# A change to a kernel

A Trainium2 kernel in Tile. Each change is traced through the code before it is run; then its result is given, and at the end why.

## The inputs

From the reference program:

~~~python
D_MODEL = 1024
BATCH = 1
SEQ = 2048
DEPTH = 1
DEC_BATCH = 8
DEC_SEQ = 16
PAST_LEN = 2048
CHUNK = 64
RET_HEADS = 4
RET_DK = 128
RET_DV = 128
RET_THETA = 10000.0
RET_W = RET_HEADS * RET_DV
SWA_HEADS = 8
SWA_KV_HEADS = 2
SWA_HD = 64
SWA_REP = SWA_HEADS // SWA_KV_HEADS
SWA_WINDOW = 128
SWA_NB = SWA_WINDOW // CHUNK
SWA_ROT_DIM = SWA_HD // 4
SWA_THETA = 500000.0
SWA_W = SWA_HEADS * SWA_HD
MIX_W = RET_W + SWA_W
D_FF = 4 * D_MODEL
PROJ_SPLITS = (RET_HEADS * RET_DK, RET_HEADS * RET_DK, RET_W, RET_W, SWA_W, SWA_KV_HEADS * SWA_HD, SWA_KV_HEADS * SWA_HD)
PROJ_OFFSETS = tuple(int(o) for o in np.cumsum(PROJ_SPLITS)[:-1])
PROJ_W = int(sum(PROJ_SPLITS))
ALPHA = (2.0 * DEPTH) ** 0.25
BETA = (8.0 * DEPTH) ** -0.25
LN_EPS = 1e-5
GN_EPS = 1e-5
NEG_INF = -1e30
kernel_name = "hybrid_retention_swa_streaming_step"
_drawn_inputs = setup_inputs
def setup_inputs(seed: int = 0) -> dict:
    key = jax.random.key(seed)
    ks = jax.random.split(key, 16)
    win = min(SWA_WINDOW, PAST_LEN)
    f32 = jnp.float32
    return {
        "x_prompt": jax.random.normal(ks[0], (BATCH, SEQ, D_MODEL), f32),
        "x_sample": jax.random.normal(ks[1], (DEC_BATCH, DEC_SEQ, D_MODEL), f32),
        "cache_swa_k": jax.random.normal(ks[2], (DEPTH, DEC_BATCH, win, SWA_KV_HEADS, SWA_HD), f32),
        "cache_swa_v": jax.random.normal(ks[3], (DEPTH, DEC_BATCH, win, SWA_KV_HEADS, SWA_HD), f32),
        "state_ret": 0.5 * jax.random.normal(ks[4], (DEPTH, DEC_BATCH, RET_HEADS, RET_DK, RET_DV), f32),
        "w_in": jax.random.normal(ks[5], (DEPTH, D_MODEL, PROJ_W), f32) * D_MODEL ** -0.5,
        "ret_gn_w": 1.0 + 0.02 * jax.random.normal(ks[6], (DEPTH, RET_W), f32),
        "swa_sinks": 0.5 * jax.random.normal(ks[7], (DEPTH, SWA_HEADS), f32),
        "w_out": jax.random.normal(ks[8], (DEPTH, MIX_W, D_MODEL), f32) * (MIX_W ** -0.5) * BETA,
        "ln1_w": 1.0 + 0.02 * jax.random.normal(ks[9], (DEPTH, D_MODEL), f32),
        "ln1_b": 0.02 * jax.random.normal(ks[10], (DEPTH, D_MODEL), f32),
        "w_up": jax.random.normal(ks[11], (DEPTH, D_MODEL, D_FF), f32) * D_MODEL ** -0.5,
        "w_down": jax.random.normal(ks[12], (DEPTH, D_FF, D_MODEL), f32) * (D_FF ** -0.5) * BETA,
        "ln2_w": 1.0 + 0.02 * jax.random.normal(ks[13], (DEPTH, D_MODEL), f32),
        "ln2_b": 0.02 * jax.random.normal(ks[14], (DEPTH, D_MODEL), f32),
    }
def setup_inputs(seed=0):
    import zlib
    import numpy as np
    out = dict(_drawn_inputs(seed))
    spreads = {}
    factors = {'ret_gn_w': 23.077,
     'swa_sinks': 64.0,
     'ln1_w': 2.733,
     'ln1_b': 2.766,
     'ln2_w': 7.536,
     'ln2_b': 7.888,
     'cache_swa_k': 2.799}
    for name, (base, spread) in spreads.items():
        noise = np.random.default_rng([zlib.crc32(name.encode()), seed]).standard_normal(out[name].shape)
        drawn = base * np.exp(spread * noise) if base else spread * noise
        out[name] = __import__('jax').numpy.asarray(drawn.astype(out[name].dtype))
    for name, factor in factors.items():
        out[name] = (out[name] * factor).astype(out[name].dtype)
    return out
~~~

## The kernel

This version passes the check below. Parts that the changes do not touch are left out, as marked.

~~~python
import math
from contextlib import ExitStack
import concourse.bass as bass
import concourse.tile as tile
from concourse import mybir
from concourse._compat import with_exitstack
F32 = mybir.dt.float32
F32R = mybir.dt.float32r
AF = mybir.ActivationFunctionType
ALU = mybir.AluOpType
AX = mybir.AxisListType
P = 128
DM = 1024
KT = 8
NT = 17
SAMPLE = 16
RH = 4
DK = 128
FB = 32
FG = 2
ALPHA = 2.0 ** 0.25
# ... lines 22 to 28 stand in the diff
C_SM = 24
C_TRI = 32
C_BTRI = C_TRI + P
# ... lines 32 to 35 left out
    return math.exp(math.log1p(-(2.0 ** (-5.0 - h))) * e)
MARGIN = 0.3
WARM = 3
# ... lines 39 to 44 stand in the diff
        self.free = {"PE": 0.0, "ACT": 0.0, "DVE": 0.0, "POOL": 0.0, "SP": 0.0, "DMA": 0.0}
        self.wr, self.rd, self.fence = {}, {}, {}
        self.tasks, self.seq, self.clock, self.inside = [], 0, 0.0, False
# ... lines 48 to 51 left out
    def region(ap):
# ... lines 53 to 56 left out
        st = max(1, dims[0][0])
# ... lines 58 to 73 left out
    def ready(self, *aps, eng="PE"):
        out = 0.0
        for ap in aps:
            name, reg = self.region(ap)
            if name:
                out = max(out, self.latest(self.wr, name, reg, eng), self.fence.get(name, 0.0))
        return out
    def soon(self, *aps):
        return self.ready(*aps) + MARGIN
# ... lines 83 to 107 left out
    def last(self, name):
        return max([t for tab in (self.wr, self.rd) for t, _ in tab.get(name, {}).values()] + [0.0])
    def add(self, gen):
        self.seq += 1
        t = [self.now, self.seq, gen, False]
        self.tasks.append(t)
        self.step(t)
        return t
# ... lines 116 to 129 left out
    def until(self, cond):
        n = 0
        while not cond():
# ... lines 133 to 136 left out
            assert n < 20000, "the tasks wait for each other"
@with_exitstack
def tile_layer(ctx: ExitStack, tc: tile.TileContext, A: dict, O: dict):
    nc = tc.nc
    cpool = ctx.enter_context(tc.tile_pool(name="cpool", bufs=1))
    sb = ctx.enter_context(tc.tile_pool(name="sb", bufs=1))
    dpool = ctx.enter_context(tc.tile_pool(name="dpool", bufs=1, space=bass.MemoryType.DRAM))
    psp = ctx.enter_context(tc.tile_pool(name="psp", bufs=1, space=bass.MemoryType.PSUM))
    ctx.enter_context(tc.manual_schedule())
    S = Sched()
# ... lines 147 to 153 left out
    def room(tag, n=1):
        return live[tag] + n <= CAP[tag]
    def take(tag, shape, dt=F32):
        if not room(tag):
            assert not S.inside, f"no room in {tag}"
            S.until(lambda: room(tag))
        live[tag] += 1
        cnt[0] += 1
        t = (psp if tag in PS else sb).tile(shape, dt, tag=tag, bufs=CAP[tag], name=f"{tag}_{ph[0]}_{cnt[0]}")
        name = t.tensor.name if hasattr(t, "tensor") else t.name
        tag_of[name] = tag
        S.fence[name] = min(freed[tag])
        freed[tag].remove(S.fence[name])
        return t
    lent, spare_blocks = [], []
# ... lines 169 to 178 left out
    def drop(*tiles):
        for t in tiles:
            name = t.tensor.name if hasattr(t, "tensor") else t.name
            mine = [u for u in lent if u.tensor.name == name]
            if mine:
                i = (t.offset % DM) // 512
                spare_blocks.append(mine[0][:, 512 * i:512 * i + 512])
                continue
            tag = tag_of.pop(name)
            live[tag] -= 1
            freed[tag].append(S.last(name) + S.ALIEN)
            for tab in (S.wr, S.rd):
                tab.pop(name, None)
    def wait_room(tag, n=1):
        while not room(tag, n):
            yield S.now + 0.3
    def tiny(n, tag="tiny"):
        cnt[0] += 1
        return sb.tile([P, n], F32, tag=tag, bufs=36 if tag == "tiny" else 6, name=f"{tag}_{ph[0]}_{cnt[0]}")
# ... lines 198 to 204 left out
    def matmul(out, lhsT, rhs, start, stop, again=False):
        n = size(rhs)
        cost = max(0.110, n * 0.4167e-3 + 0.0135) if rhs.dtype == F32R else max(0.12, n * 1.67e-3)
        if lhsT.shape[0] == 64 or out.shape[0] == 64:
            cost *= 0.55
        S.run("PE", lambda: nc.tensor.matmul(out, lhsT, rhs, start=start, stop=stop, skip_group_check=again),
              [out], [lhsT, rhs], cost)
    def transpose(out, in_):
        S.run("PE", lambda: nc.tensor.transpose(out, in_, ident), [out], [in_], 0.110)
    def act(out, in_, func, scale=1.0, bias=None, accum=None):
        kw = {"scale": scale}
        if bias is not None:
            kw["bias"] = bias
        if accum is not None:
            kw["accum_out"] = accum
        n = len(aps(scale, bias, accum))
        S.run("ACT", lambda: nc.scalar.activation(out, in_, func, **kw), aps(out, accum), aps(in_, scale, bias),
              0.06 + 0.83e-3 * size(out) + 0.09 * n)
# ... lines 223 to 228 left out
    def copy(out, in_):
        n = size(out)
        ta = S.start_of("ACT", [out], [in_]) + 0.06 + 0.83e-3 * n
        tv = S.start_of("DVE", [out], [in_]) + dcost(out) + 0.3
        (acopy if ta <= tv else vcopy)(out, in_)
# ... lines 234 to 243 left out
    def affine(out, in_, w, b):
        n = size(out)
        ta = S.start_of("ACT", [out], [in_]) + 0.24 + 0.83e-3 * n
        tv = S.start_of("DVE", [out], [in_]) + dcost(out) + 0.3
        if ta <= tv:
            act(out, in_, AF.Identity, scale=w, bias=b)
        else:
            vts(out, in_, w, b, ALU.mult, ALU.add)
# ... lines 252 to 280 left out
    lnT = cpool.tile([P, 16], F32, name="lnT")
# ... lines 282 to 286 left out
    at = [0] * RH
# ... lines 288 to 295 left out
    NF = FB // FG
    LEFT = ("11", "S3", "S2", "S1", "12", "S4", "22")
    kept = [[dpool.tile([P, DM], F32, name=f"kept_{j}_{i}") for i in range(7)] for j in range(NF)]
    kept_d = [[dpool.tile([P, DM], F32, name=f"keptd_{j}_{i}") for i in range(7)] for j in range(max(STR))]
    DOWN = ("11", "S3", "S2", "S1", "22", "12", "S4")
    UP = ("11", "12", "S3", "S2", "S1", "S4", "22")
    LEFT_LOOP = ("11", "S3", "S2", "S1", "12", "S4", "22")
    SIDE = ((0, "11"), (0, "12"), (0, "S2"), (0, "S3"), (0, "S1"), (1, "11"), (0, "S4"), (0, "22"), (1, "12"),
            (1, "S2"), (1, "S3"), (1, "S1"), (1, "S4"), (1, "22"))
    ENDING = ((0, "S1"), (1, "11"), (0, "S4"), (1, "12"), (1, "S2"), (0, "22"), (1, "S1"), (1, "S3"), (1, "S4"),
              (1, "22"))
    def plan(gi):
        out = [("U", 0, "11"), ("U", 0, "12"), ("U", 1, "11"), ("U", 1, "12"), ("U", 2, "11"), ("U", 2, "12"),
               ("U", 0, "S3"), ("U", 0, "S2"),
# ... lines 310 to 319 stand in the diff
        return out
    def left_order(j, made):
        if j == 0:
# ... lines 323 to 325 left out
    wseq = []
    for gi in range(len(GROUPS)):
        wseq += [("raw", (gi, "kv", p), A["wskv"][p]) for p in range(2)]
        wseq += [("raw", (gi, "sq", p), A["wsq"][p]) for p in range(4)]
        wseq += [("raw", (gi, "ret", h, p), A["wret"][h, p]) for h in range(RH) for p in range(4)]
        wseq += [("raw", (gi, "out", nh, p), A["wout"][nh, p]) for nh in range(2) for p in range(4)]
        if gi:
# ... lines 333 to 340 stand in the diff
            made = gi == 0 and j > 0
            up_[j] = [("up", (gi, "up", f), A["wup"][f]) for f in range(2 * j, 2 * j + 2)] if made else []
            up_[j] += [("op", (gi, "op") + jo, None) for jo in left_order(j, made)]
        dn_ = [[("raw", (gi, "dn", f), A["wdn"][f]) for f in range(fg * FG, fg * FG + FG)] for fg in range(NF)]
        wseq += up_[0]
        for j in range(2, NF):
            wseq += dn_[j - 2] + up_[j]
        wseq += dn_[NF - 2] + dn_[NF - 1]
    raws, pieces = {}, {}
    halves = {key[1:]: dpool.tile([2, P, DM], F32, name="halves_" + "_".join(map(str, key[1:])))
              for kind, key, src in wseq
              if kind == "raw" and key[0] == 0 and (key[1] != "dn" or key[2] >= 2 * min(STR[1:]))}
    def weight_loader():
        for kind, key, src in wseq:
# ... lines 355 to 371 left out
    def weight_splitter():
        temps = {}
        for kind, key, src in wseq:
# ... lines 375 to 402 left out
            for i in range(n):
                sl = slice(i * DM // n, (i + 1) * DM // n)
# ... lines 405 to 415 left out
    def first_operands():
        for j in range(2):
# ... lines 418 to 423 left out
            todo = [("11", a11, None), ("12", a12, None), ("S3", None, (a11, a21, ALU.subtract)), ("22", a22, None),
# ... lines 425 to 448 left out
    def right_operands():
# ... lines 450 to 464 left out
        def save(j, o, w):
            yield S.ready(w, eng="SP") - 0.3
            dma(kept_d[j][DOWN.index(o)], w.bitcast(F32))
# ... lines 468 to 473 left out
        for j in range(max(STR)):
            while ph[0] == "0mlp":
                yield S.now + 1.0
            if tag == "raw" and (j == EARLY or late[0]):
# ... lines 478 to 484 stand in the diff
            held[0] -= 2 * (tag == "w")
            for i, t in enumerate(src):
                dma(t, A["wdn"][2 * j + i])
# ... lines 488 to 507 left out
        yield S.ready(h, l, eng="SP") - 0.3
# ... lines 509 to 511 left out
        gi, what, j, o = key
# ... lines 513 to 526 left out
        yield S.ready(r0, r1, eng="DVE")
# ... lines 528 to 543 left out
        yield S.ready(src, eng="ACT")
# ... lines 545 to 551 left out
        yield S.ready(w, eng="SP") - 0.3
# ... lines 553 to 555 left out
    def idle(eng="DVE", slack=SLACK):
# ... lines 557 to 568 left out
        if key in stores:
            finish(stores.pop(key))
        if key in owner:
# ... lines 572 to 574 left out
    xraws, xblocks, xcount, xissued = {}, {}, {}, set()
    xlist = [(gi, b) for gi, tiles in enumerate(GROUPS) for b in range((len(tiles) + 2) // 3)]
    def x_part(gi, b, p):
        w = P * len(GROUPS[gi][3 * b:3 * b + 3])
        off = (sum(len(g) for g in GROUPS[:gi]) + 3 * b) * P * DM
# ... lines 580 to 587 stand in the diff
        xraws[gi, b, p] = r
        xissued.add((gi, b, p))
    def x_first():
# ... lines 591 to 595 left out
    def x_loader():
        for gi, b in xlist[1:]:
            while open_x[0] < gi:
# ... lines 599 to 603 left out
        for gi, b in xlist:
# ... lines 605 to 621 left out
        for kk in range(2):
            drop(*xblocks.pop((gi, b, kk)))
    open_x = [0]
    def mm3(ps, lh, ll, rh, rl, first, last, again=False):
# ... lines 626 to 635 left out
        yield S.ready(t, eng="POOL")
        gtt(r, t, mhalf, ALU.pow)
        yield S.ready(r, eng="DVE") - 0.3
# ... lines 639 to 641 left out
        yield S.ready(sums, eng="DVE")
# ... lines 643 to 650 left out
        yield S.ready(v, eng="DVE")
# ... lines 652 to 672 left out
    def load_last_ln():
        wb = [[take("y", [P, 512]) for _ in range(2)] for _ in range(2)]
        for i in range(2):
            for nh in range(2):
                dma(wb[i][nh], A["ln"][2 + i][512 * nh:512 * nh + 512].partition_broadcast(P))
        return wb
# ... lines 679 to 688 left out
    def kv_task(t, si, ps, kTall, vall):
# ... lines 690 to 696 left out
        yield S.ready(krf, eng="DVE")
        rope_small(kr, 2, t, kb[:, P:2 * P])
        if t >= NT - 2:
            nm = "p" if t == NT - 2 else "s"
# ... lines 701 to 704 left out
        yield from wait_room("rt")
        tp = take("rt", [P, P])
# ... lines 707 to 710 left out
    def sq_task(t, ps, qT):
        yield from wait_room("u3")
        qs = take("u3", [P, 8, 64])
        qf = qs.rearrange("p h d -> p (h d)")
        act(qf, ps, AF.Copy, scale=0.125)
        drop(ps)
        yield S.ready(qf, eng="DVE")
        yield from wait_room("xT")
        qb = take("xT", [P, 256])
        rope_small(qs, 8, t, qb)
        drop(qb)
        yield S.soon(qf)
        yield from wait_room("rt")
        tp = take("rt", [P, 4, P])
        for j in range(4):
            transpose(tp[:, j, :], qf[:, P * j:P * j + P])
        drop(qs)
        nb = 8 if t == SAMPLE else 2
        copy(qT.rearrange("p (c j t) -> p c j t", c=nb, j=4), tp.rearrange("p j (c t) -> p c j t", c=nb))
# ... lines 730 to 772 stand in the diff
                vtt(den[:, cs], den[:, cs], es[:, cs], ALU.add)
                vrecip(rec[:, cs], den[:, cs])
                for g in range(2):
                    r = rec[:, 4 * c + 2 * g:4 * c + 2 * g + 2].unsqueeze(2).broadcast_to([P, 2, hi - lo])
                    vtt(pb[g][:, :, sl], pb[g][:, :, sl], r, ALU.mult)
            yield S.soon(*pb)
            while not (room("sw", 2) and room("u3", 2)):
                yield S.now + 0.3
            ph_, pts = take("sw", [P, 2, 2 * P]), [take("u3", [P, 3, 2 * P]) for g in range(2)]
            hq = P if t > 0 else 64
            for hp in range(2):
                for g in range(2):
                    transpose(ph_[0:hq, g, P * hp:P * hp + P], pb[g][:, hp, P:P + hq])
            for g in range(2):
                while not room("sw"):
                    yield S.now + 0.3
                pt = take("sw", [P, 2, 2 * P])
                for c in range(2):
                    for hp in range(2):
                        if whole[c] is not None:
                            transpose(pt[:, c, P * hp:P * hp + P], pb[g][:, hp, 256 * c:256 * c + P])
                drop(pb[g])
                c0 = 0 if t > 0 else 1
                copy(pts[g][:, c0:2, :], pt[:, c0:2, :])
                copy(pts[g][0:hq, 2, :], ph_[0:hq, g, :])
# ... lines 798 to 819 stand in the diff
        qT = qTs[ti]
        for hb in range(2):
            yield from wait_room("u3", 5)
            kt, cv, vn = take("u3", [P, 4, 144]), take("u3", [P, 4, P]), take("u3", [32, 4, P])
            dma(kt[:, :, 0:128], A["ck"][4 * hb:4 * hb + 4].rearrange("b p k -> p b k"))
            dma(cv, A["cv"][4 * hb:4 * hb + 4].rearrange("b k f -> k b f"))
            ks = si * P + 64 * hb
            vcopy(kt[:, :, 128:144], kTall[:, ks:ks + 64].rearrange("p (b t) -> p b t", b=4))
            gzero(vn)
            yield S.ready(vn, eng="SP")
            for i in range(4):
                b = 4 * hb + i
                dma(vn[0:16, i, :], vall[16 * b:16 * b + 16, si, :])
            yield S.soon(kt, cv, vn, qT)
            for pr in range(2):
# ... lines 835 to 838 left out
                for i in range(2):
                    b = 4 * hb + 2 * pr + i
                    for g in range(2):
                        gs = slice(64 * g, 64 * g + 64)
                        matmul(ps[gs, i, :], qT[gs, 64 * b:64 * b + 64], kt[gs, 2 * pr + i, :], True, True)
                mx, nm, den, es, rec = tiny(2), tiny(2), tiny(2), tiny(2), tiny(2)
# ... lines 845 to 866 left out
                pts = take("u3", [P, 4, P])
# ... lines 868 to 871 left out
                yield from wait_room("sw")
# ... lines 873 to 880 left out
                for g in range(2):
                    gs = slice(64 * g, 64 * g + 64)
# ... lines 883 to 888 left out
    def ret_task(t, h, ps, rope_t, mix):
# ... lines 890 to 905 left out
        k = r[:, 1].rearrange("p u f -> p (u f)")
        act(vd, v, AF.Copy, scale=cst[:, C_VS + col:C_VS + col + 1])
# ... lines 908 to 913 stand in the diff
        copy(qk, bk[:, 0:2, :])
        yield S.soon(qk)
        sp, op, kv = bk[:, 2, :], bk[:, 3, :], bk[:, 0, :]
        matmul(sp, qk[:, 1, :], qk[:, 0, :], True, True)
        vstt(sm, sp, cst[:, C_KS + col:C_KS + col + 1], btri if smp else tri, ALU.mult, ALU.mult)
        yield S.soon(sm)
        s = state[h]
        alone = t == 0
        if smp:
            matmul(op, sm, v, True, False)
            yield from wait_room("u3", 4)
            hs = [slice(64 * hb, 64 * hb + 64) for hb in range(2)]
# ... lines 926 to 937 left out
            kvs = [take("sw", [P, 512]) for hb in range(2)]
# ... lines 939 to 941 left out
            for hb in range(2):
                matmul(kvs[hb], k[hs[hb], :], vm[hs[hb]].rearrange("p b e -> p (b e)"), True, True)
            drop(qp, vm)
            for hb in range(2):
                so = sold[hb].rearrange("p b e -> p (b e)")
                vstt(so, so, gamma_pow(h, 16), kvs[hb], ALU.mult, ALU.add)
            drop(*kvs)
            yield S.ready(*sold, eng="SP")
            for hb in range(2):
                dma(O["ret_s"][h][:, 4 * hb:4 * hb + 4, :], sold[hb])
            drop(*sold)
# ... lines 953 to 958 stand in the diff
            matmul(kv, k, vd, True, True)
            at[h] = t + 1
        bs, mv = tiny(12, "tiny12"), tiny(2)
        bn_stats(bs[:, 0:6], op)
        bn_aggr(mv, bs[:, 0:6])
        if not smp:
            if alone:
# ... lines 966 to 973 left out
        yield S.soon(sm)
        transpose(bk[:, 1, :], sm)
        drop(bundle)
        act(mix[:, h, :], bk[:, 1, :], AF.Copy, scale=gnh[:, h:h + 1])
        drop(bk)
    def ln1_task(ti, n, z, wt, bt, st, R, made, part):
        mv = tiny(2)
        bn_aggr(mv, st.rearrange("p (c x) -> p c x", c=2))
        r = yield from rstd_task(mv[:, 1:2], LN_EPS)
        nb = tiny(1)
        vstt(nb, mv[:, 0:1], -1.0, r, ALU.mult, ALU.mult)
# ... lines 985 to 991 stand in the diff
        key = ti // 2
        def put(name, src):
            h, l = (x[:, :, o:o + w] for x in R[name])
            yield S.ready(src, eng="ACT")
# ... lines 996 to 1017 stand in the diff
                    part[key, 3 + kk] = S.add(put("11" if kk == 0 else "21", t))
                    made.add((key, 0, kk))
                elif kk == 0:
                    while (key, 0, 0) not in made or not part[key, 3][3]:
                        yield S.now + 0.3
                    t1 = part[key, 0]
                    vtt(t1, t, t1, ALU.subtract)
                    puts.append(S.add(put("T1", t1)))
                    part[key, 2] = t
                else:
                    puts.append(S.add(put("22", t)))
                    t1, t4, t3 = part[key, 0], part[key, 1], part[key, 2]
                    vtt(t3, t, t3, ALU.subtract)
                    puts.append(S.add(put("T3", t3)))
                    while (key, 0, 1) not in made or not (puts[0][3] and part[key, 4][3]):
                        yield S.now + 0.3
                    yield S.ready(t3, eng="DVE")
                    vtt(t1, t, t1, ALU.subtract)
                    puts.append(S.add(put("T2", t1)))
                    yield S.ready(t1, eng="DVE")
                    vtt(t4, t4, t1, ALU.subtract)
# ... lines 1039 to 1048 stand in the diff
            yield from idle()
            vtt(z[i], z[i], wt[:, 512 * i:512 * i + 512], ALU.mult)
    def alpha_task(*ts):
# ... lines 1052 to 1057 left out
    def shift_task(z, bt, scaled, base):
        while not all(t[3] for t in scaled):
            yield S.now + 0.3
        for i in range(2):
            yield from idle("DVE", 0.3)
            if i and base is not None:
                vtt(z[i], z[i], base, ALU.subtract)
            else:
                vtt(z[i], z[i], bt[:, 512 * i:512 * i + 512], ALU.add)
    def sum_task(y, out):
        yield S.ready(y, eng="ACT")
        act(y, y, AF.Copy, accum=out)
    def ln2_task(t, z, wt, bt, st, ends, sums):
        while not all(t[3] for t in sums):
            yield S.now + 0.2
        yield from norm_task(z, wt, bt, st, 9.0 if ends else 0.4, not ends)
        for nh in (1, 0):
# ... lines 1075 to 1086 stand in the diff
    def relu2(c, clipped):
        ta = S.start_of("ACT", [c], [c]) + (2 - clipped) * (0.06 + 0.83e-3 * size(c))
        if ta < S.start_of("DVE", [c], [c]) + dcost(c) + 0.2:
# ... lines 1090 to 1094 left out
    def split_task(c, f, v, W, n, hT):
        while f not in hT and not room("u3", 2):
# ... lines 1097 to 1101 left out
        parts = [(slice(a, b), hh[:, o:o + b - a], hl[:, o:o + b - a]) for a, b, o in cuts]
        yield S.ready(c, eng="ACT")
        for sl, h, l in parts:
            acopy(h, c[:, sl])
        yield S.ready(hh, eng="DVE")
        for sl, h, l in parts:
# ... lines 1108 to 1110 left out
        yield S.ready(ps, eng="ACT")
# ... lines 1112 to 1117 left out
        yield S.ready(ps, eng="DVE")
# ... lines 1119 to 1129 left out
        yield S.ready(ps, eng="ACT")
# ... lines 1131 to 1163 left out
        yield S.ready(a21, eng="DVE")
# ... lines 1165 to 1168 left out
        yield S.ready(a21, eng="DVE")
# ... lines 1170 to 1190 left out
        while not all(t[3] for t in tasks):
# ... lines 1192 to 1194 left out
    def norm_end(tasks, ts):
        while not all(t[3] for t in tasks):
            yield S.now + 0.3
        drop(*ts)
    def finish(*tasks):
        S.until(lambda: all(t[3] for t in tasks))
    E, turn, taken, at_pair, late = None, [0], [], [0], [False]
# ... lines 1202 to 1206 left out
    ps = take("mm", [P, 512])
# ... lines 1208 to 1214 left out
    for gi, tiles in enumerate(GROUPS):
# ... lines 1216 to 1218 left out
        slot = {t: i + 1 for i, t in enumerate(sorted(tiles))}
        def proj(ti, keys, width, last_w, last_x):
            return proj_side([ti], keys, width, last_w, last_x)[0]
        def proj_side(tis, keys, width, last_w, last_x):
            per = DM // width
            pss = [take("mm" if not i or not room("sw") else "sw", [P, width]) for i in range(len(tis))]
            b = tis[0] // 3
            for k in range(0, KT, per):
                for ti, ps in zip(tis, pss):
                    o = (ti % 3) * P
                    for kt in range(k, k + per):
                        hw, lw = weight(keys[k // per])
# ... lines 1231 to 1240 left out
        pss = [take("sw", [P, 256]) for _ in range(3)]
        kv_tasks = []
        for p in range(4):
            for ti in range(3):
# ... lines 1245 to 1249 left out
                if p == 3 and ti == 0:
                    kTall, vall = take("kvln", [P, 7 * P]), take("kvln", [P, 7, P])
# ... lines 1252 to 1256 left out
        for ti in range(3, n):
            kv_tasks.append(S.add(kv_task(tiles[ti], slot[tiles[ti]], proj(ti, keys, 256, ti == n - 1, False), kTall, vall)))
        ph[0] = f"{gi}sq"
        mixr = [None] * n
        mixs, qTs, sq_tasks = [None] * n, [None] * n, [None] * n
        keys = [(gi, "sq", p) for p in range(4)]
        swa = []
        for ti, t in enumerate(tiles):
            ps = proj(ti, keys, 512, ti == n - 1, False)
            if ti == 0:
                finish(*kv_tasks)
                if gi < len(GROUPS) - 1:
                    i = slot[max(t for t in tiles if t != SAMPLE)]
                    dma(carry[gi][:, 0, :], kTall[:, i * P:i * P + P])
                    dma(carry[gi][:, 1, :], vall[:, i, :])
            qTs[ti] = take("y", [P, 512])
            mixs[ti] = take("y", [P, 4, P])
            sq_tasks[ti] = S.add(sq_task(t, ps, qTs[ti]))
            if ti == 0:
                swa = [S.add(swa_task(tiles, slot, sq_tasks, qTs, kTall, vall, mixs))]
        ph[0] = f"{gi}ret"
        rope = take("xT", [P, 6, P])
# ... lines 1279 to 1290 stand in the diff
            keys = [(gi, "ret", h, p) for p in range(4)]
            if h == 2 and SAMPLE in tiles:
                finish(*swa)
                ti = tiles.index(SAMPLE)
                swa.append(S.add(swa_sample_task(ti, slot[SAMPLE], sq_tasks, qTs, kTall, vall, mixs[ti])))
            for tis in [[ti] for ti in range(n - 2)] + ([[n - 2, n - 1]] if gi == 1 else [[n - 2], [n - 1]]):
# ... lines 1297 to 1300 left out
                pss = proj_side(tis, keys, 512, tis[-1] == n - 1, h == RH - 1 and (ti % 3 == 2 or tis[-1] == n - 1))
                for ti, ps in zip(tis, pss):
# ... lines 1303 to 1311 left out
        lw, lb = load_ln()
        R, made, part = {}, set(), {}
# ... lines 1314 to 1316 left out
        for ui, u in enumerate(units):
            nh, ti = u
            t = tiles[ti]
            if ui + 1 < len(units):
                stage_mix(units[ui + 1])
            finish(mts[u])
            ps = take("mm", [P, 512])
            for kt in range(KT):
                key = (gi, "out", nh, kt // 2)
                hw, lw_ = weight(key)
                mh, ml = boxes[u][kt // 4]
                o = (kt % 2) * 512
# ... lines 1329 to 1335 stand in the diff
            drop(ps)
            if not nh:
                stats[ti] = cpool.tile([P, 12], F32, tag=f"st{ti}", bufs=1, name=f"st_{gi}_{ti}")
            bn_stats(stats[ti][:, 6 * nh:6 * nh + 6], z[ti][nh])
            if ui == n // 2 and gi:
                late[0] = True
            if nh:
# ... lines 1343 to 1346 left out
                ln_tasks[ti] = S.add(ln1_task(ti, n, z[ti], lw, lb, stats[ti], R, made, part))
        ph[0] = f"{gi}mlp"
        W = P * n // 2
        hT, up_tasks, ln2_tasks = {}, {}, []
# ... lines 1351 to 1361 left out
        def bank(wide=False):
# ... lines 1363 to 1367 left out
        def up_unit(j, order):
            tasks = up_tasks[j] = []
            banks, s1, s2, s4, t4 = {}, [], [], [], None
            whole = j < STR[gi]
# ... lines 1372 to 1374 left out
            def add(gen):
                tasks.append(S.add(gen))
                return tasks[-1]
            def sink(u, v):
                def keep(c):
# ... lines 1380 to 1382 left out
            def ready(o):
                if o in ("11", "12"):
                    return all((c, 3 + (o == "12")) in part and part[c, 3 + (o == "12")][3] for c in pairs)
                return all((c, 1) in made for c in pairs)
# ... lines 1387 to 1396 left out
            for o in order:
                if o == "11":
                    t1 = add(keep_task(go(o, "a", True), W, s1))
# ... lines 1400 to 1405 left out
                elif o == "S2":
                    finish(t1)
                    t2 = add(keep_task(go(o, "a", False), W, s2))
                elif o == "S1":
                    finish(t2)
                    t4 = add(keep_task(go(o, "a", False), W, s4))
                    if "d" in banks:
                        add(add_task(s4, banks["d"][:, 0:W], False, sink(1, 1), now))
                elif o == "S4":
                    finish(t4)
                    add(direct_task(go(o, "a", False), W, sink(0, 1)))
                else:
                    S.until(lambda: len(s4) > 1)
# ... lines 1419 to 1425 stand in the diff
            for c in pairs:
                ps = bank()
                sl = slice(P * c, P * c + P)
                for i, (t, (wh, wl)) in enumerate(zip(ts, ws)):
                    mm3(ps, t[:, 0, sl], t[:, 1, sl], wh, wl, i == 0, i == 1)
                if o in E:
                    if p == 0:
                        acopy(E[o][c], ps)
                    else:
                        vtt(E[o][c], E[o][c], ps, ALU.add)
                else:
                    v, nh = {"12": (0, 0), "S4": (0, 1), "22": (1, 0), "S1": (1, 1)}[o]
# ... lines 1438 to 1448 left out
        def downs(fs, last):
# ... lines 1450 to 1453 left out
            banks, sts, sums = {}, {}, {}
# ... lines 1455 to 1469 left out
            for k, (ti, nh) in enumerate(items):
# ... lines 1471 to 1475 left out
                if gi:
                    finish(combines[ti // 2])
                vtt(y, y, ps, ALU.add)
                drop(ps)
                if last:
                    if not nh:
                        sts[ti] = tiny(12, "tiny12") if ends else tiny(2)
                    if ends:
                        bn_stats(sts[ti][:, 6 * nh:6 * nh + 6], y)
                    else:
                        sums.setdefault(ti, []).append(S.add(sum_task(y, sts[ti][:, nh:nh + 1])))
# ... lines 1487 to 1492 stand in the diff
                    pass
        def shift():
            return [S.add(shift_task(z[ti], lb, ln_tasks, z[ti + 1][1] if gi and ti % 2 == 0 else None))
                    for ti in range(n)]
        if not gi:
# ... lines 1498 to 1503 left out
            for j in range(2, NF):
# ... lines 1505 to 1507 left out
                dn = downs((2 * j - 4, 2 * j - 3), False)
# ... lines 1509 to 1516 left out
                drain(dn, u)
            open_x[0] = gi + 1
            lw, lb = load_last_ln()
            drain(downs(range(2 * NF - 4, 2 * NF), True))
            S.add(norm_end(ln2_tasks, lw + lb))
            continue
        S.until(lambda: not live["raw"])
        e = [take("raw", [P, 2, 512]) for _ in range(4)] + [take("st", [P, 512])]
        acc = [t[:, i, :] for t in e[:4] for i in range(2)] + [e[4]]
        E = {o: acc[3 * i:3 * i + 3] for i, o in enumerate(("11", "S2", "S3"))}
        us, shifts = {}, []
# ... lines 1528 to 1533 stand in the diff
                us[j] = up_unit(j, [o_ for i_, o_ in SIDE if not i_] if j == STR[gi] else
                                [o_ for w_, j_, o_ in plan(gi) if (w_, j_) == ("U", j)])
            if not shifts and (w, j, o) == ("U", 0, "S3"):
                shifts = shift()
# ... lines 1538 to 1543 stand in the diff
        drain(*last)
        S.until(lambda: lent and all_back())
        kvs, lent[:], spare_blocks[:] = list(lent), [], []
        drop(*kvs)
        lw, lb = load_last_ln()
        dn = downs(range(FB - 4, FB), True)
        finish(*combines)
        drop(*e)
        E = None
        open_x[0] = gi + 1
        drain(dn)
        ends = S.add(norm_end(ln2_tasks, lw + lb))
# ... lines 1556 to 1584 left out
def kernel(**inputs):
# ... lines 1586 to 1590 left out
    I = {k: np.asarray(v) for k, v in inputs.items()}
    x = np.concatenate([I["x_prompt"].reshape(2048, DM), I["x_sample"].reshape(P, DM)], 0)
    xt = []
    for tiles in GROUPS:
# ... lines 1595 to 1625 left out
    feeds, A, O = {}, {}, {}
    for k, a in arrays.items():
        a = np.ascontiguousarray(a)
        feeds[f"in_{k}_dram"] = a
        A[k] = nc.dram_tensor(f"in_{k}_dram", a.shape, _mybir.dt.from_np(a.dtype), kind="ExternalInput").ap()
    for k, s in outs.items():
        O[k] = nc.dram_tensor(f"out_{k}_dram", s, _mybir.dt.float32, kind="ExternalOutput").ap()
# ... lines 1633 to 1635 left out
    R = {k: res[f"out_{k}_dram"] for k in outs}
# ... lines 1637 to 1641 left out
~~~

## The check

Each version is built for the chip and then run in the instruction-level simulator with its race detector on. The run must end, and the outputs must be finite and agree with the reference within bounds. A version can fail by a data race, a semaphore race, a deadlock, NaN or inf, wrong values, a read of memory that it has not written, or a refusal by the build. The simulator fills memory that was never written with NaN and refuses most reads of bytes that still belong to an earlier tile. Tile gives a tile its slot at its first write; tiles of one tag take their slots in the order in which the code first writes them, while other ready work may be reordered; a deadlock over slots is found when the kernel is built.

## Change 1, to the kernel above

~~~diff
--- before.py
+++ after.py
@@ -22,7 +22,7 @@
 LN_EPS = 1e-5
 GN_EPS = 1e-5
 GROUPS = [[0, 1, 2, 3, 4], [5, 6, 7, 8, 9, 10], [16, 11, 12, 13, 14, 15]]
-STR = [0, 14, 14]
+STR = [0, 16, 14]
 EARLY = 8
 AHEAD = 5
 C_KS, C_VS, C_E2 = 0, 8, 16
@@ -39,6 +39,7 @@
 QUIET = 1.0
 XSLACK = 2.5
 SLACK = 1.0
+JOIN = 4.0
 class Sched:
     ALIEN, OWN = 0.2, 0.07
     def __init__(self):
@@ -310,10 +311,10 @@
                ("U", 1, "S3"), ("U", 0, "S1"), ("U", 1, "S2"), ("U", 0, "S4"), ("U", 0, "22"), ("U", 1, "S1"),
                ("U", 1, "S4"), ("U", 1, "22")]
         for p in range(STR[gi] // 2):
-            us = [("U", 2 * p + 2 + i, o) for i, o in SIDE]
+            us = [("U", 2 * p + 2 + i, o) for i, o in SIDE if 2 * p + 2 + i < NF]
             if not p:
                 us = us[2:]
-            if 2 * p + 2 == STR[gi]:
+            if 2 * p + 2 == STR[gi] < NF:
                 us = [u for u in us if u[1] == STR[gi]][:4]
             for i, o in enumerate(DOWN):
                 out += us[len(us) * i // 7:len(us) * (i + 1) // 7] + [("D", p, o)]
@@ -333,8 +334,9 @@
             for w, j, o in plan(gi):
                 wseq += [("op", (gi, "op", j, o), None)] if w == "U" else \
                         [("op", (gi, "dop", 2 * j + i, o), None) for i in range(2)]
-            wseq += [("op", (gi, "op", NF - 2 + i, o), None) for i, o in ENDING]
-            wseq += [("raw", (gi, "dn", f), A["wdn"][f]) for f in range(FB - 4, FB)]
+            if STR[gi] < NF:
+                wseq += [("op", (gi, "op", NF - 2 + i, o), None) for i, o in ENDING]
+                wseq += [("raw", (gi, "dn", f), A["wdn"][f]) for f in range(FB - 4, FB)]
             continue
         up_ = {}
         for j in [0] + list(range(2, NF)):
@@ -478,7 +480,7 @@
                 while ph[0] != "1mlp" or E is None:
                     yield S.now + 1.0
                 tag, held[0] = "w", 4
-            while j > EARLY and at_pair[0] < j - EARLY:
+            while j > EARLY and at_pair[0] < 0.85 * (j - EARLY):
                 yield S.now + 1.0
             yield from space(2)
             src = [take(tag, [P, DM]) for _ in range(2)]
@@ -580,8 +582,9 @@
         if p % 2 == 0:
             yield from wait_room("xT", 2)
             xblocks[gi, b, p // 2] = (take("xT", [P, 4, 384], F32R), take("xT", [P, 4, 384], F32R))
-        tag = "raw" if gi else "u3"
-        yield from wait_room(tag)
+        tag = "u3" if not gi else "w" if STR[gi - 1] == NF else "raw"
+        while not room(tag) or (tag == "w" and len(xraws) > 1):
+            yield S.now + 0.3
         r = take(tag, [P, 2, w])
         src = A["xt"][off + 2 * P * w * p:off + 2 * P * w * (p + 1)]
         dma(r, src.rearrange("(p k t) -> p k t", p=P, k=2))
@@ -730,43 +733,54 @@
         drop(tp)
     def swa_task(tiles, slot, sq_tasks, qTs, kTall, vall, mixs):
         gsl = [slice(0, 64), slice(64, 128)]
-        for ti, t in enumerate(tiles):
-            if t == SAMPLE:
-                continue
-            while not sq_tasks[ti] or not sq_tasks[ti][3]:
-                yield S.now + 0.5
-            qT = qTs[ti]
+        todo = [(ti, t) for ti, t in enumerate(tiles) if t != SAMPLE]
+        def spans(t):
+            return [(0, 192, 0), (64, 256, 192)] if t > 0 else [(128, 192, 128), (128, 256, 256)]
+        def have(ti):
+            return bool(sq_tasks[ti]) and sq_tasks[ti][3]
+        def keys_of(t):
             k0 = (slot[t] - 1) * P
-            win = [(0, 192, 0), (64, 256, 192)] if t > 0 else [(128, 192, 128), (128, 256, 256)]
+            return kTall[:, k0:k0 + 2 * P]
+        def scores(ti, t):
+            out = []
+            for c, (lo, hi, at_) in enumerate(spans(t)):
+                ps = [take("sw", [P, 2, hi - lo]) for g in range(2)]
+                for hp in range(2):
+                    for g, gs in enumerate(gsl):
+                        matmul(ps[g][:, hp, :], qTs[ti][gs, 256 * c + 128 * hp:256 * c + 128 * hp + 128],
+                               keys_of(t)[gs, lo:hi], True, True)
+                out.append(ps)
+            drop(qTs[ti])
+            return out
+        pss = None
+        for i, (ti, t) in enumerate(todo):
+            if pss is None:
+                while not have(ti):
+                    yield S.now + 0.5
+                yield S.soon(qTs[ti], keys_of(t))
+                while not room("sw", 4):
+                    yield S.now + 0.3
+                pss = scores(ti, t)
             whole = [0 if t > 0 else None, 1]
             half = [(1, slice(0, 64)), (0, slice(64, 128)) if t > 0 else None]
             while not room("u3", 2):
                 yield S.now + 0.3
             pb = [take("u3", [P, 2, 3 * P]) for g in range(2)]
             mx, nm, den, es, rec = tiny(8), tiny(8), tiny(8), tiny(8), tiny(8)
-            for c, (lo, hi, at_) in enumerate(win):
-                sl = slice(at_, at_ + hi - lo)
-                yield S.soon(qT, kTall[:, k0:k0 + 2 * P])
-                while not room("sw", 2):
-                    yield S.now + 0.3
-                ps = [take("sw", [P, 2, hi - lo]) for g in range(2)]
-                for hp in range(2):
-                    for g, gs in enumerate(gsl):
-                        matmul(ps[g][:, hp, :], qT[gs, 256 * c + 128 * hp:256 * c + 128 * hp + 128],
-                               kTall[gs, k0 + lo:k0 + hi], True, True)
-                if c:
-                    drop(qT)
+            for c, ps in enumerate(pss):
                 cs = slice(4 * c, 4 * c + 4)
                 for g in range(2):
                     vmax(mx[:, 4 * c + 2 * g:4 * c + 2 * g + 2], ps[g])
                 vstt(nm[:, cs], mx[:, cs], -1.0, nsink[:, 0:4], ALU.mult, ALU.min)
                 vtt(es[:, cs], nm[:, cs], sink[:, 0:4], ALU.add)
+            for c, (ps, (lo, hi, at_)) in enumerate(zip(pss, spans(t))):
+                sl = slice(at_, at_ + hi - lo)
+                cs = slice(4 * c, 4 * c + 4)
                 yield S.ready(nm[:, cs], eng="ACT")
                 for g in range(2):
                     for hp in range(2):
-                        i = 4 * c + 2 * g + hp
-                        act(pb[g][:, hp, sl], ps[g][:, hp, :], AF.Exp, bias=nm[:, i:i + 1],
-                            accum=den[:, i:i + 1])
+                        j = 4 * c + 2 * g + hp
+                        act(pb[g][:, hp, sl], ps[g][:, hp, :], AF.Exp, bias=nm[:, j:j + 1], accum=den[:, j:j + 1])
                 drop(*ps)
                 act(es[:, cs], es[:, cs], AF.Exp)
                 yield S.ready(den[:, cs], es[:, cs], eng="DVE")
@@ -798,22 +812,26 @@
                 drop(pt)
             drop(ph_)
             yield S.soon(*pts)
-            while not room("sw", 2):
+            nxt = todo[i + 1] if i + 1 < len(todo) else None
+            joined = nxt is not None and have(nxt[0]) and S.soon(qTs[nxt[0]], keys_of(nxt[1])) < S.now + JOIN
+            if joined:
+                yield S.soon(qTs[nxt[0]], keys_of(nxt[1]), *pts)
+            while not (room("rt") and room("sw", 4)) if joined else not room("sw"):
                 yield S.now + 0.3
-            pv = [take("sw", [P, 256]) for c in range(2)]
-            for c in range(2):
-                for g, gs in enumerate(gsl):
-                    if whole[c] is not None:
-                        matmul(pv[c][gs, :], vall[:, slot[t] - 1 + c, gs], pts[g][:, c, :], True, not half[c])
-            for c in range(2):
-                for g, gs in enumerate(gsl):
-                    if half[c]:
-                        w, qs = half[c]
-                        matmul(pv[c][gs, :], vall[qs, slot[t] - 1 + w, gs], pts[g][qs, 2, :], whole[c] is None, True)
+            pv = take("rt" if joined else "sw", [P, 2, 256])
+            parts = [(c, g, slice(0, P), whole[c], c) for c in range(2) for g in range(2) if whole[c] is not None]
+            parts += [(c, g, half[c][1], half[c][0], 2) for c in range(2) for g in range(2) if half[c]]
+            begun = set()
+            for k, (c, g, ks, w, p_) in enumerate(parts):
+                gs = gsl[g]
+                matmul(pv[gs, c, :], vall[ks, slot[t] - 1 + w, gs], pts[g][ks, p_, :], g not in begun,
+                       k >= len(parts) - 2, True)
+                begun.add(g)
+            pss = scores(*nxt) if joined else None
             drop(*pts)
             for c in range(2):
-                copy(mixs[ti][:, :, 64 * c:64 * c + 64], pv[c].rearrange("p (j t) -> p j t", j=4))
-            drop(*pv)
+                copy(mixs[ti][:, :, 64 * c:64 * c + 64], pv[:, c, :].rearrange("p (j t) -> p j t", j=4))
+            drop(pv)
     def swa_sample_task(ti, si, sq_tasks, qTs, kTall, vall, mix):
         while not sq_tasks[ti] or not sq_tasks[ti][3]:
             yield S.now + 0.5
@@ -908,6 +926,7 @@
         yield S.soon(r)
         yield from wait_room("rt")
         bk = take("rt", [P, 4, P])
+        yield S.fence[bk.tensor.name] + 0.1
         transpose(bk[:, 0, :], q)
         transpose(bk[:, 1, :], k)
         qk = a.rearrange("p x u f -> p x (u f)")
@@ -953,6 +972,8 @@
         else:
             while at[h] != t:
                 yield S.now + 0.3
+            if not alone:
+                yield S.soon(s)
             matmul(op, sm, v, True, alone)
             if not alone:
                 matmul(op, qk[:, 0, :], s, False, True)
@@ -985,7 +1006,8 @@
         yield S.ready(nb, eng="ACT")
         for half in z:
             act(half, half, AF.Identity, scale=r, bias=nb)
-        odd = ti == n - 1 and n % 2
+        odd_group = n % 2
+        odd = ti == n - 1 and odd_group
         roles = ((0, 0, 64), (1, 64, 128)) if odd else ((ti % 2, 0, P),)
         o = P * (ti // 2)
         w = 64 if odd else P
@@ -996,22 +1018,26 @@
             acopy(h, src)
             yield S.ready(h, eng="DVE")
             vtt(l, src, h.bitcast(F32), ALU.subtract)
-        puts = []
+        puts, mine = [], []
+        if roles[-1][0] == 0:
+            part[key, "other"] = mine
         for kk in range(2):
             yield S.soon(z[kk])
             yield from wait_room("sw")
             tp = take("sw", [P, 4, P])
             for j in range(4):
                 transpose(tp[:, j, :], z[kk][:, P * j:P * j + P])
+            while not (room("y") or odd_group and room("u3")):
+                yield S.now + 0.3
+            whole = take("u3" if odd_group and room("u3") else "y", [P, 4, P])
+            mine.append(whole)
+            yield S.ready(tp, eng="ACT")
+            for j in range(4):
+                k = 4 * kk + j
+                affine(whole[:, j, :], tp[:, j, :], lnT[:, k:k + 1], lnT[:, 8 + k:9 + k])
+            drop(tp)
             for role, c0, c1 in roles:
-                yield from wait_room("y")
-                t = take("y", [P, 4, w])
-                yield S.ready(tp, eng="ACT")
-                for j in range(4):
-                    k = 4 * kk + j
-                    affine(t[:, j, :], tp[:, j, c0:c1], lnT[:, k:k + 1], lnT[:, 8 + k:9 + k])
-                if role == 1 and kk == 1:
-                    drop(tp)
+                t = whole[:, :, c0:c1]
                 yield S.ready(t, eng="DVE")
                 if role == 0:
                     part[key, kk] = t
@@ -1039,10 +1065,8 @@
                     puts.append(S.add(put("T4", t4)))
                     while not all(p[3] for p in puts):
                         yield S.now + 0.2
-                    drop(t, t3, t1, t4)
+                    drop(*mine, *part.get((key, "other"), ()))
                     made.add((key, 1))
-            if not (roles[-1][0] == 1 and kk == 1):
-                drop(tp)
         while not all((c, 1) in made for c in range((n + 1) // 2)):
             yield S.now + 0.3
         for i in range(2):
@@ -1075,12 +1099,13 @@
             yield S.ready(z[nh], eng="SP")
             dma(O["y"][t][:, 512 * nh:512 * nh + 512], z[nh])
             drop(z[nh])
-    def mix_task(halves, box, last):
+    def mix_task(halves, box, last, kept):
         for half in halves:
-            yield from wait_room("u3", 2)
-            a, b = take("u3", [P, 4, P], F32R), take("u3", [P, 4, P], F32R)
+            tag = kept or "u3"
+            yield from wait_room(tag, 2)
+            a, b = take(tag, [P, 4, P], F32R), take(tag, [P, 4, P], F32R)
             split(a, b, half)
-            if last:
+            if last or kept:
                 drop(half)
             box.append((a, b))
             yield S.now
@@ -1279,12 +1304,16 @@
         dma(rope[:, 0:n, :], A["rope"][goff:goff + n].rearrange("t p c -> p t c"))
         ret_tasks = {}
         units = [(nh, ti) for nh in range(2) for ti in (0, 1, 2, 4, 3, 5)[:n]]
+        keep = ("y", "y", "u3", "y", "u3") if n == 5 else None
         boxes, mts, xrs = {}, {}, {}
         def stage_mix(u):
             nh, ti = u
             finish(*[ret_tasks[h, ti] for h in range(RH)])
-            boxes[u] = []
-            mts[u] = S.add(mix_task((mixr[ti], mixs[ti]), boxes[u], nh == 1))
+            if nh and keep:
+                boxes[u], mts[u] = boxes[0, ti], mts[0, ti]
+            else:
+                boxes[u] = []
+                mts[u] = S.add(mix_task((mixr[ti], mixs[ti]), boxes[u], nh == 1, keep and keep[ti]))
             xrs[u] = take("y", [P, 512])
             dma(xrs[u], A["xn"][tiles[ti]][:, 512 * nh:512 * nh + 512])
         for h in range(RH):
@@ -1329,7 +1358,7 @@
                 mm3(ps, mh[:, kt % 4, :], ml[:, kt % 4, :], hw[:, o:o + 512], lw_[:, o:o + 512], kt == 0, kt == KT - 1)
                 if ti == units[-1][1] and kt % 2:
                     done_with(key)
-                if kt % 4 == 3:
+                if kt % 4 == 3 and (nh or not keep):
                     drop(mh, ml)
             z[ti][nh] = xrs[u]
             vstt(z[ti][nh], xrs[u], ALPHA, ps, ALU.mult, ALU.add)
@@ -1419,7 +1448,7 @@
                     add(add_task(s2, go(o, "d", False), True, sink(1, 0), now))
                 yield
         def down_product(p, o):
-            at_pair[0] = p
+            at_pair[0] = p + DOWN.index(o) / 7
             js = (2 * p, 2 * p + 1)
             S.until(lambda: all(o in ops[j] for j in js))
             ts, ws = [ops[j].pop(o) for j in js], [weight((gi, "dop", j, o)) for j in js]
@@ -1487,6 +1516,12 @@
                 if last and nh:
                     ln2_tasks.append(S.add(ln2_task(t, z[ti], lw, lb, sts[ti], ends, sums.get(ti, []))))
                 yield
+        def last_norm_task(t, zs, wt, bt, combined):
+            while not combined[3]:
+                yield S.now + 0.3
+            st = tiny(2)
+            sums = [S.add(sum_task(zs[nh], st[:, nh:nh + 1])) for nh in range(2)]
+            yield from ln2_task(t, zs, wt, bt, st, False, sums)
         def drain(*gens):
             for g in gens:
                 for _ in g:
@@ -1528,6 +1563,8 @@
         turn, taken = [0], [0] * NF
         for w, j, o in plan(gi):
             if w == "D":
+                if j == NF // 2 - 1:
+                    open_x[0] = gi + 1
                 down_product(j, o)
                 continue
             if j not in us:
@@ -1538,6 +1575,15 @@
                 S.add(lend_norm(shifts, lw, lb))
             next(us[j])
         combines = [S.add(combine_task(c, z, E)) for c in pairs]
+        if STR[gi] == NF:
+            kvs, lent[:], spare_blocks[:] = list(lent), [], []
+            drop(*kvs)
+            lw, lb = load_last_ln()
+            S.add(norm_end(combines, e))
+            ln2_tasks += [S.add(last_norm_task(tiles[ti], z[ti], lw, lb, combines[ti // 2])) for ti in range(n)]
+            S.add(norm_end(ln2_tasks, lw + lb))
+            E = None
+            continue
         last = us[NF - 2], up_unit(NF - 1, [o for i, o in ENDING if i])
         for i, _ in ENDING:
             next(last[i])
~~~

### Trace

1. The hunks, in order.
- `STR = [0, 16, 14]`, `JOIN`; `plan` and `wseq` drop up units with index ≥ NF and the ENDING and "dn" tail for group 1.
- `right_operands`: pacing by `0.85 * (j - EARLY)`; `at_pair` becomes fractional.
- `x_part`: tag "w" for the x loads of group 2.
- `swa_task`: `scores()` takes four "sw" tiles; the softmax loop is split in two.
- `pv` becomes one PSUM tile `[P, 2, 256]` (tag "rt" or "sw") with new start and stop flags; the next scores follow it.
- `ret_task`: two extra yields.
- `ln1_task`: one `whole` tile per kk; drops go through `mine` and `part[key, "other"]`.
- `mix_task`, `stage_mix`: splits kept over both nh when n == 5.
- `last_norm_task`, an earlier `open_x`, a new ending for `STR[gi] == NF`.

2. Plan counts. NF = 32 // 2 = 16. Group 1 runs p = 0..7. At p = 6 the up units are 14 and 15, whole since `j < STR[gi]`. At p = 7 the indices 16 and 17 are filtered and `us[0:0]` is empty. `kept_d` grows to `max(STR)` = 16, and j = 15 reads `wdn[30]`, `wdn[31]`, inside FB = 32. `halves` uses `min(STR[1:])` = 14, unchanged. The counts agree.

3. Size of `pv`. 2 × 256 × 4 B = 2048 B, exactly one bank. Before, `pv[0]` and `pv[1]` were two live tiles and so two banks. Now c = 0 is columns 0..255 and c = 1 is columns 256..511 of one bank.

4. `parts` for t > 0: `whole = [0, 1]`, `half = [(1, 0:64), (0, 64:128)]`.
- k0: c0 g0, keys 0:128, start True, out partitions 0..63.
- k1: c0 g1, start True, out partitions 64..127.
- k2: c1 g0, k3: c1 g1, keys 0:128, start False.
- k4: c0 g0, k5: c0 g1, keys 0:64, `vall[0:64, slot, gs]`.
- k6: c1 g0, k7: c1 g1, keys 64:128, `vall[64:128, slot - 1, gs]`, stop True.
The operands equal the old ones: `slot[t] - 1 + w` with w = whole[c] = c, and `pts[g][qs, 2, :]`.

5. Do the flags accumulate properly? The Trainium skill, "PSUM — Partial Sum Buffer", says a start clears the written-bits of the whole bank on the quadrants written, and that one start per bank × quadrant works for groups on disjoint columns. k0 clears quadrants 0-1 and k1 clears 2-3, which leaves k0's bits alone. k2 and k3 find columns 256..511 clear and overwrite. k4..k7 add where the bits are set. For t = 0 the parts are (c1 g0), (c1 g1) with start, then (c0 g0), (c0 g1) with keys 0:64, overwriting clear columns. The sums are right, and `again=True` skips the group check.

6. Which row tiles write this bank? A matmul's row position follows the start partition of `lhsT` and `rhs`. k4 and k5 contract over partitions 0..63. k6 and k7 contract over partitions 64..127, a different row tile. k4 writes bank quadrants 0-1 and k6 writes quadrants 0-1 of the same bank; k5 and k7 share quadrants 2-3 in the same way. The same page states that different row tiles may not access one bank at once, that software must synchronise them, and that two such writes into one bank × quadrant raise the collision error. The Trainium skill, "TensorE: Matmul & The Clock Gate", shows matmuls on different row groups running concurrently, a few ns apart.

7. Is anything between k5 and k6 a wait? The loop issues the eight matmuls back to back with no yield. Tile gives two TensorE instructions into one bank queue order only, which does not cover different row tiles. Start order and end order on the queue do not prevent overlap in time. k4 is 256 columns long, k5 sits on another column tile and can run beside it, so k6 can begin while k4 still streams. In the old code the keys 0:64 halves went to `pv[0]` and the keys 64:128 halves to `pv[1]`, and that separation by tile was the guard; the hunk removes it. At t = 0 only rows 0..63 follow the full-row matmuls, so the first exposure is t = 1 of group 0, in its attention phase, and it recurs for every later non-sample tile. This is an unordered PSUM bank conflict.

8. `scores`. `ps[g]` is `[P, 2, 192]`, 1536 B, one tile per g. g = 0 uses rows 0..63 and g = 1 rows 64..127, in separate tiles, so these row tiles stay in separate banks. `room("sw", 4)` is tested before both calls, and no yield falls between the test and the takes; `pv` moves to "rt" when joined, so four suffices. `drop(qTs[ti])` follows all eight matmuls. After a joined step the task holds four "sw" tiles until the exps drop them, before `room("sw", 2)` is asked. `CAP["sw"]` is left out.

9. Split softmax loop. `nm[:, cs]` and `es[:, cs]` are written for both c in the first loop and read in the second. `den` is written by the accumulator output before `vtt(den...)`. Renaming `i` to `j` protects the outer `i` that `todo[i + 1]` needs. Five `tiny` tiles per trip, as before.

10. `ln1_task` in group 0, n = 5. ti = 0 has role 0, key 0, and registers `part[0, "other"] = mine`; the list fills at each kk. ti = 1 drops its own two tiles and those two, after waiting on `(key, 0, 1) in made` and `part[key, 4]`. ti = 4 is odd, key 2: `roles[-1][0]` is 1, nothing is registered, and `mine` is dropped once. `whole` is written in full by four `affine` calls before any slice is read, and `tp` is dropped after them. In the odd case t1, t3, t4 are disjoint column halves of the two tiles. These keys are reset with `part` per group.

11. Kept mixes. For n = 5 each `half` is dropped after its one split; nh = 1 reuses `boxes[0, ti]` and drops at `kt % 4 == 3`. Four tiles per ti stay live: 12 in "y", 8 in "u3". Whether the caps hold depends on `CAP`, which is left out; a shortfall would stop the build.

12. New ending of group 1. `e` is released by `norm_end(combines, e)` after all combines, and `last_norm_task` waits on `combines[ti // 2]` before `sum_task` writes `st[:, nh]`. `E = None` is set after `combine_task(c, z, E)` received E as an argument. `drop(*kvs)` comes without the `all_back()` wait of the other path; who borrows the lent blocks is left out. A x load for group 2 under tag "w" is `[P, 2, 384]`, 3072 B, below a `[P, DM]` slot.

13. Weighing. The flags, indices and tile lifetimes close on the printed lines. Steps 11 and 12 rest on caps and lending code that are left out and give no shown fault. Step 7 is present in the instruction stream on every schedule: k4 and k6 write one bank × quadrant from row tiles 0 and 64 with no wait, first at t = 1, well before the group 1 ending. The forecast is a PSUM bank conflict reported as a data race.

Verdict before the run: it fails with a data race (chance of passing: 27 in 100).

### Result

The version failed with a data race.

~~~text
PsumBankConflict: PSUM bank conflict (core 0): PE WRITE(rt_0ret_136_1031) and the earlier PE WRITE(rt_0ret_136_1031) both use PSUM bank 7, partitions 0-31, and nothing orders them: the earlier instruction is PE instruction #328 and engine PE is only synchronized with PE instructions through #313. PSUM collision: two Tensor Engine matmuls from different row tiles (stationary operands at SBUF partitions 0 and 64, tiling mode 64x64) write the same PSUM bank quadrant (partitions 0-63 and 0-63) without ordering. The PE array runs different row tiles of one tiling mode concurrently; on trn2 this is NRT error 1004 (PSUM_COLLISION) at 4 or more fp32 columns per matmul and silently wrong sums at 1-2 columns.
Prior Instruction I-1036 :  PE Matmult out=[dt.float32@rt_0ret_136_1031_set:[[512, 64], [1, 256]]] in=[dt.float32@u3_0ret_128_989_set+512:[[768, 64], [1, 256]], dt.float32@kvln_0kv_38_493_set+256:[[896, 64], [1, 64]]] start_tensor_calc=False stop_tensor_calc=False tile_size=(64, 64) tile_position=(0, 0) 
Current Instruction I-1038 :  PE Matmult out=[dt.float32@rt_0ret_136_1031_set+256:[[512, 64], [1, 256]]] in=[dt.float32@u3_0ret_128_989_set+49664:[[768, 64], [1, 256]], dt.float32@kvln_0kv_38_493_set+57472:[[896, 64], [1, 64]]] start_tensor_calc=False stop_tensor_calc=True tile_size=(64, 64) tile_position=(64, 0) 
~~~

## Trying a fix

Step 7 already found it: the message's I-1036 (tile position 0, columns from 0) is k4 and I-1038 (position 64, columns from 256) is k6, both in `rt_0ret_136_1031`, bank 7, partitions 0-63. A repair can give each `c` its own bank again without costing `scores` its four.

~~~diff
--- before.py
+++ after.py
@@ -817,20 +817,22 @@
             if joined:
                 yield S.soon(qTs[nxt[0]], keys_of(nxt[1]), *pts)
-            while not (room("rt") and room("sw", 4)) if joined else not room("sw"):
+            while not room("sw", 2):
                 yield S.now + 0.3
-            pv = take("rt" if joined else "sw", [P, 2, 256])
-            parts = [(c, g, slice(0, P), whole[c], c) for c in range(2) for g in range(2) if whole[c] is not None]
-            parts += [(c, g, half[c][1], half[c][0], 2) for c in range(2) for g in range(2) if half[c]]
-            begun = set()
-            for k, (c, g, ks, w, p_) in enumerate(parts):
-                gs = gsl[g]
-                matmul(pv[gs, c, :], vall[ks, slot[t] - 1 + w, gs], pts[g][ks, p_, :], g not in begun,
-                       k >= len(parts) - 2, True)
-                begun.add(g)
+            joined = joined and room("rt", 2) and room("sw", 4)
+            pv = [take("rt" if joined else "sw", [P, 256]) for c in range(2)]
+            for c in range(2):
+                for g, gs in enumerate(gsl):
+                    if whole[c] is not None:
+                        matmul(pv[c][gs, :], vall[:, slot[t] - 1 + c, gs], pts[g][:, c, :], True, not half[c])
+            for c in range(2):
+                for g, gs in enumerate(gsl):
+                    if half[c]:
+                        w, qs = half[c]
+                        matmul(pv[c][gs, :], vall[qs, slot[t] - 1 + w, gs], pts[g][qs, 2, :], whole[c] is None, True)
             pss = scores(*nxt) if joined else None
             drop(*pts)
             for c in range(2):
-                copy(mixs[ti][:, :, 64 * c:64 * c + 64], pv[:, c, :].rearrange("p (j t) -> p j t", j=4))
-            drop(pv)
+                copy(mixs[ti][:, :, 64 * c:64 * c + 64], pv[c].rearrange("p (j t) -> p j t", j=4))
+            drop(*pv)
     def swa_sample_task(ti, si, sq_tasks, qTs, kTall, vall, mix):
         while not sq_tasks[ti] or not sq_tasks[ti][3]:
~~~

Of the half matmuls, row tile 0 now writes only `pv[0]` and row tile 64 only `pv[1]`, two live tiles and so two banks, each with its own start and stop. The join survives wherever two "rt" and four "sw" slots are free; otherwise the step takes two "sw" slots as the passing version did, so no task waits on a second "rt". Caps are left out. The larger risk is a later fault in the kept mixes or the new group 1 ending, which this failure may hide. Chance of passing: 66 in 100.

The patched version passed the check.

The run confirms that the version with one bank per `c` passes; it was not run on a chip. The patch cures the fault: the half matmuls over rows 0..63 write only `pv[0]` and those over rows 64..127 only `pv[1]`, while the full-row matmuls still write both. A second bank is one repair and not the only one: a wait that orders the later half matmuls after the earlier ones would also meet the rule. It gives up the one-bank `pv`, and the wait for room to join: a trip without two free "rt" and four free "sw" slots goes unjoined. `CAP` is left out, so the pass does not show how often a join happens.

## Why change 1 failed

The rule, from the message and the Trainium skill, "PSUM — Partial Sum Buffer", which agree: matmuls from different row tiles of one tiling mode run concurrently and must not write one bank × quadrant unordered. Disjoint columns do not help.

The fault would show on a chip too: at 256 columns the page gives error 1004 (not run on a chip).

The trace in hindsight. Steps 6 and 7 decided it and hold: the run bore out the pair, the row tiles and the first exposure at t = 1. The name `rt_0ret` adds that this trip was `joined` and that the tile was taken while `ph[0]` was `0ret`, so "attention phase" in step 7 fits the task and not the kernel's phase.

Steps 8, 11 and 12 rested on left-out lines (`CAP`, the lending code behind `drop(*kvs)` without `all_back()`). The patched version keeps those lines, except for the room test and the `pv` take that step 8 counted, so in the simulator the kept lines showed no fault. The one-start-per-quadrant flags of step 5 are gone from the patched version, so no completed run confirms them. No second fault appeared. The width of 192 in step 8 holds for t > 0 only; at t = 0 the score tiles are `[P, 2, 64]` and `[P, 2, 128]`, which still fit one bank each.

To carry over. When a change merges two PSUM tiles into one bank, list the start partition of `lhsT` and `rhs` for each matmul into it: two matmuls of one tiling mode from different row tiles into the same quadrant, with nothing but queue order between them, can collide even on disjoint columns and with correct start flags.
